# A change to a kernel

A Trainium2 kernel in Tile. Each change is traced through the code before it is run; then its result is given, and at the end why.

## The inputs

From the reference program:

~~~python
D_MODEL = 2048
BATCH = 1
SEQ = 256
DEPTH = 1
GRID_W = 64
CTX_LEN = 256
HEAD_DIM = 128
N_HEADS = D_MODEL // HEAD_DIM
N_KV_HEADS = N_HEADS // 4
WINDOW = 128
BLOCK = 128
C_CONV = D_MODEL
CONV_K = 31
FFN_HIDDEN = -(-8 * D_MODEL // (3 * 256)) * 256
ROPE_BASE = 10000.0
ALPHA = (2.0 * DEPTH) ** 0.25
BETA = (8.0 * DEPTH) ** -0.25
EPS = 1e-6
NEG_INF = -1e30
Q_COLS = N_HEADS * HEAD_DIM
KV_COLS = N_KV_HEADS * HEAD_DIM
OFF_K = Q_COLS
OFF_V = OFF_K + KV_COLS
OFF_GLU = OFF_V + KV_COLS
OFF_GATE = OFF_GLU + 2 * C_CONV
IN_COLS = OFF_GATE + 2 * D_MODEL
kernel_name = 'hybrid_gqa_conformer_dit_layer'
_first_inputs = setup_inputs
_narrow_inputs = setup_inputs
~~~

The reference program's inputs, by name, type and shape:

~~~text
x: float32 [1, 256, 2048]
c: float32 [1, 2048]
ctx: float32 [1, 256, 2048]
c_ctx: float32 [2048]
w_mod: float32 [1, 2048, 12288]
b_mod: float32 [1, 12288]
w_in: float32 [1, 2048, 11264]
attn_sink: float32 [1, 16]
conv_w: float32 [1, 31, 2048]
conv_b: float32 [1, 2048]
conv_norm_g: float32 [1, 2048]
conv_norm_b: float32 [1, 2048]
w_attn_proj: float32 [1, 2048, 2048]
w_conv_proj: float32 [1, 2048, 2048]
w_out: float32 [1, 2048, 2048]
ln1_g: float32 [1, 2048]
ln1_b: float32 [1, 2048]
w_ffn_in: float32 [1, 2048, 11264]
w_ffn_out: float32 [1, 5632, 2048]
ln2_g: float32 [1, 2048]
ln2_b: float32 [1, 2048]
~~~

## The kernel

This version passes the check below. Parts that the changes do not touch are left out, as marked.

~~~python
from contextlib import ExitStack
import numpy as np
import concourse.bass as bass
import concourse.tile as tile
from concourse import mybir
from concourse._compat import with_exitstack
F32 = mybir.dt.float32
F32R = mybir.dt.float32r
AF = mybir.ActivationFunctionType
OP = mybir.AluOpType
AX = mybir.AxisListType
ET = mybir.EngineType
PSUM = bass.MemoryType.PSUM
P = 128
SEQ = 256
D = 2048
KT = D // P
H = 16
HKV = 4
G = H // HKV
DH = 128
NK = 512
FF = 5632
NF = FF // P
TAPS = 31
PAD = TAPS // 2
GRID_W = 64
ALPHA = 2.0 ** 0.25
EPS = 1e-6
NEG = -1e30
SCALE = DH ** -0.5
OFF_K = H * DH
OFF_V = OFF_K + HKV * DH
OFF_A = OFF_V + HKV * DH
OFF_GT = OFF_A + D
OFF_GA = OFF_GT + D
OFF_GC = OFF_GA + D
LOADS = 4
HEAD_LOADS = 5
PIECES = (2, 2, 1, 1, 1)
RAWS = 3
TCKW = {}
SPLITS = 2
URGENT = 2000
BUDGET = (3.1, 2.9, 3.1, 3.1)
ROWS = (60, 35, 0, 45, 50, 70, 60, 25)
LN1_DVE = ((0, 2), ())
LN1_FROM = -1
LN1_TO = 1
LN1_MANUAL = {ET.PE, ET.SP, ET.DVE}
MANUAL = {ET.PE, ET.SP, ET.DVE}
MEMSET = 1
START_GAP = 1
ACT_TAPS = ()
Z_GAP = 4
LAST = 0
ROW_HALF = 1
EXTRA = 0.9
LATE = 5
FO_MAN = -1
LAST_COLS = ((0, 512), (512, 256), (768, 256))
OUT_COLS = (((0, 1024), (1024, 1024)), ((0, 512), (512, 512), (1024, 512), (1536, 256), (1792, 256)))
PE_ROWS = {"g1": 8}
ROW_GAP = 2
# ... lines 65 to 88 left out
def layer(ctx, tc, x, c, cx, c_ctx, w_mod, b_mod, w_in, attn_sink, conv_w, conv_b, conv_norm_g, conv_norm_b,
          w_attn_proj, w_conv_proj, w_out, ln1_g, ln1_b, w_ffn_in, w_ffn_out, ln2_g, ln2_b, consts, out):
    nc = tc.nc
    pe, act, dve, sp = nc.tensor, nc.scalar, nc.vector, nc.sync
    cp = ctx.enter_context(tc.tile_pool(name="cp", bufs=1))
    sb = ctx.enter_context(tc.tile_pool(name="sb", bufs=1))
    pp = ctx.enter_context(tc.tile_pool(name="pp", bufs=1, space=PSUM))
    ctx.enter_context(tc.manual_schedule(engines={ET.PE, ET.SP}))
    def t16(shape, name, dt=F32):
        return sb.tile(shape, dt, name=name, tag="t16", bufs=7)
    def t8(shape, name, dt=F32):
        return sb.tile(shape, dt, name=name, tag="t8", bufs=2)
    def sg(name, shape=(P, 512), dt=F32):
        return sb.tile(list(shape), dt, name=name, tag="sg", bufs=6)
    def small(n, name):
        return sb.tile([P, n], F32, name=name, tag="small" + name, bufs=2)
    def mm(name):
        return pp.tile([P, 512], F32, name=name, tag="mm", bufs=4)
    def aux(name):
        return pp.tile([P, 512], F32, name=name, tag="aux", bufs=2)
    def big(name):
        return pp.tile([P, 2, 512], F32, name=name, tag="big", bufs=1)
    flip = [0, True]
    def copy(o, i):
        flip[0] ^= 1
        if flip[0] or not flip[1]:
            act.activation(o, i, AF.Copy)
        else:
            dve.tensor_copy(o, i)
    def hi_lo(hi, lo, src):
        act.activation(hi, src, AF.Copy)
        dve.tensor_sub(lo, src, hi.bitcast(F32))
    cst = cp.tile([P, 1028], F32, name="cst")
    ident = cst[:, 0:128]
    ones = cst[:, 896:1024]
    sel = cst[:, 1024:1026]
    eps = cst[:, 1026:1027]
    rope_c = cst[:, 128:384].rearrange("p (t d) -> p t d", t=2)
    rope_s = cst[:, 384:640].rearrange("p (t d) -> p t d", t=2)
    masks = cst[:, 640:896].rearrange("p (t d) -> p t d", t=2)
    v1 = cp.tile([P, P], F32, name="v1")
    rows = lambda a: a.rearrange("o (k f) -> (o k) f", f=P)
    cc = cp.tile([32, P], F32, name="cc")
    sp.dma_start(cc[0:16], rows(c))
    sp.dma_start(cc[16:32], rows(c_ctx))
    sp.dma_start(cst[:, 0:128], consts[:, 0:128])
    act.dma_start(cst[:, 128:1028], consts[:, 128:1028])
    v2 = sb.tile([P, 4, P], F32, name="v2", tag="sg", bufs=6)
    cw_rows = conv_w.rearrange("t (k f) -> (t k) f", f=P)
    act.dma_start(v1[0:32], rows(b_mod[:, 0:2 * D]))
    act.dma_start(v2[:, 0:3, :], cw_rows[0:384].rearrange("(i p) f -> p i f", p=P))
    act.dma_start(v2[0:112, 3, :], cw_rows[384:496])
    for i, a in enumerate((conv_b, conv_norm_g, conv_norm_b, ln1_g, ln1_b)):
        act.dma_start(v1[32 + 16 * i:48 + 16 * i], rows(a))
    nsink = cp.tile([P, H], F32, name="nsink")
    sink = cp.tile([P, H], F32, name="sink")
    act.dma_start(sink, bass.AP(tensor=attn_sink.tensor, offset=attn_sink.offset, ap=[[0, P], [1, H]]))
    vT = cp.tile([P, 112], F32, name="vT")
    cwT = cp.tile([P, 496], F32, name="cwT")
    csil = cp.tile([P, KT, 32], F32, name="csil")
    ones_d = cp.tile([P, P], F32, name="ones_d")
    shv = cp.tile([P, KT, 2], F32, name="shv")
    scv = cp.tile([P, KT, 2], F32, name="scv")
    mvx = cp.tile([P, 2, 2], F32, name="mvx")
    rsx = cp.tile([P, 2], F32, name="rsx")
    mvc = cp.tile([P, 2, 2], F32, name="mvc")
    rsc = cp.tile([P, 2], F32, name="rsc")
    mod2 = cp.tile([P, 2, KT], F32, name="mod2")
    AB = cp.tile([P, 2, KT], F32, name="AB")
    conv_bT, cn_gT, cn_bT, ln1_gT, ln1_bT = (vT[:, 32 + 16 * i:48 + 16 * i] for i in range(5))
    def rstd(r, var, tmp):
        dve.tensor_scalar(tmp[0], var, EPS, None, op0=OP.add)
        act.activation(tmp[1], tmp[0], AF.Sqrt)
        dve.reciprocal(r, tmp[1])
        dve.tensor_tensor(tmp[1], r, r, OP.mult)
        dve.scalar_tensor_tensor(tmp[1], tmp[0], -0.5, tmp[1], OP.mult, OP.mult)
        dve.scalar_tensor_tensor(r, tmp[1], 1.5, r, OP.add, OP.mult)
    def row_stats(xt, mv, r, name):
        st = sb.tile([P, 2, 4, 6], F32, name="st" + name, tag="st", bufs=2)
        for t in range(2):
            for q in range(4):
                dve.bn_stats(st[:, t, q, :], xt[:, t, 512 * q:512 * (q + 1)])
            dve.bn_aggr(mv[:, t, :], st[:, t])
        tm = small(4, "rs")
        rstd(r, mv[:, :, 1], (tm[:, 0:2], tm[:, 2:4]))
    units = []
    now = [0, False]
    later = {}
    def defer(f, cost, half=0, d=1):
        if now[1]:
            later.setdefault((now[0] + d, half), []).append((f, cost))
        else:
            f()
    def run_later(half):
        t = 0
        for f, cost in later.pop((now[0], half), ()):
            f()
            t += cost
        return t
    class Unit:
        pass
    def unit(kind, src, work, post=None, shape=(P, 4, 512)):
        u = Unit()
        u.kind, u.src, u.work, u.post, u.shape = kind, src, work, post, list(shape)
        u.after, u.fill, u.extra, u.keep = [], None, 0.0, False
        units.append(u)
        return u
    def wsrc(w, k0, c0, nk=4, ncol=512):
        return w[k0 * P:(k0 + nk) * P, c0:c0 + ncol].rearrange("(k p) n -> p k n", p=P)
    def emit_load(u, i):
        if u.kind in ("call", "f"):
            u.src()
            return
        h = u.shape[1] // 2
        u.raw = []
        for n in range(2):
            raw = sb.tile([P, h, u.shape[2]], F32, name=f"raw{i}{n}", tag="raw", bufs=2 * RAWS)
            sp.dma_start(raw, u.src[:, h * n:h * n + h])
            u.raw.append(raw)
    def emit_split(u, i, half, later=False):
        nk, nc_ = u.shape[1:]
        h = max(1, nk // 2)
        a = h * half
        if half == 0:
            u.hi, u.lo = [], []
            if u.keep:
                u.both = t16([P, 2, nk, nc_], f"hl{i}", F32R)
        if u.keep:
            hi, lo = u.both[:, 0, a:a + h], u.both[:, 1, a:a + h]
        else:
            hi = sb.tile([P, h, nc_], F32R, name=f"hi{i}_{a}", tag="whi", bufs=2 * SPLITS)
            lo = sb.tile([P, h, nc_], F32R, name=f"lo{i}_{a}", tag="wlo", bufs=2 * SPLITS)
        u.hi += [hi[:, k] for k in range(h)]
        u.lo += [lo[:, k] for k in range(h)]
        src = u.raw[half]
        with tc.high_priority(offset=URGENT):
            act.activation(hi, src, AF.Copy)
            if later:
                return lambda: dve.tensor_sub(lo, src, hi.bitcast(F32))
            dve.tensor_sub(lo, src, hi.bitcast(F32))
    def mm_as(ps, xh, xl, k0, u, first, last, toks=(0, 1), nk=4, cols=None):
        for ki in range(nk):
            for i, t in enumerate(toks):
                ts = slice(P * t, P * t + P)
                a, b = xh[:, k0 + ki, ts], xl[:, k0 + ki, ts]
                f, l = first and ki == 0, last and ki == nk - 1
                outs = [(ps[i], slice(0, 512))] if cols is None else \
                    [(ps[i][n], slice(512 * j, 512 * j + 512)) for n, j in enumerate(cols)]
                for o, js in outs:
                    pe.matmul(o, a, u.hi[ki][:, js], start=f, stop=False, skip_group_check=True)
                    pe.matmul(o, a, u.lo[ki][:, js], start=False, stop=False, skip_group_check=True)
                for o, js in outs:
                    pe.matmul(o, b, u.hi[ki][:, js], start=False, stop=l, skip_group_check=True)
    def mm_ws(ps, xh, xl, k0, u, first, last):
        for ct, ki in [(ct, ki) for a in (0, 2) for ct in range(4) for ki in (a, a + 1)]:
            cs = slice(P * ct, P * ct + P)
            o = ps[ct // 2][:, 256 * (ct % 2):256 * (ct % 2) + 256]
            if True:
                k = k0 + ki
                l = last and ki == 3
                pe.matmul(o, u.hi[ki][:, cs], xh[:, k, :], start=first and ki == 0 and ct % 2 == 0, stop=False,
                          skip_group_check=True)
                pe.matmul(o, u.hi[ki][:, cs], xl[:, k, :], start=False, stop=False, skip_group_check=True)
                pe.matmul(o, u.lo[ki][:, cs], xh[:, k, :], start=False, stop=l, skip_group_check=True)
    def chunk(lst, mul, w, c0, x2, post, name, rate=0, late=False):
        st = {}
        held = []
        for q in range(4):
            def work(u, q=q):
                if q == 0:
                    st["ps"] = [mm(f"{name}{i}") for i in range(2)]
                if not late:
                    mul(st["ps"], x2[0], x2[1], 4 * q, u, q == 0, q == 3)
                    return
                held.append(u)
                mul([st["ps"][0]], x2[0], x2[1], 4 * q, u, q == 0, q == 3, (0,))
                if q == 3:
                    post(st["ps"], 0)
                    for n, i in enumerate((2, 3, 0, 1)):
                        mul([st["ps"][1]], x2[0], x2[1], 4 * i, held[i], n == 0, n == 3, (1,))
                        if n == 1:
                            env["low"] = split_next()
                            ln1_rest(0, range(4))
                            env["low"] += split_next()
                    post(st["ps"], 1)
            u = unit("w", wsrc(w, 4 * q, c0), work, (lambda: post(st["ps"])) if q == 3 and not late else None)
            u.keep = late and q < 2
            lst.append(u)
            add_rows(rate)
    class Lazy:
        def __init__(self):
            self.v = [None, None]
        def __getitem__(self, i):
            return self.v[i]
    hT, hcT, aT, yT, mT, h2T = (Lazy() for _ in range(6))
    env = {}
    def load_x(src, name):
        xt = t16([P, 2, D], name)
        for t in range(2):
            sp.dma_start(xt[:, t, :], src[P * t:P * t + P, :])
        env[name] = xt
    def norm_x(name, mv, r):
        xt = env[name]
        row_stats(xt, mv, r, name)
        for t in range(2):
            dve.tensor_scalar(xt[:, t, :], xt[:, t, :], mv[:, t, 0:1], r[:, t:t + 1], op0=OP.subtract, op1=OP.mult)
        xT = t16([P, KT, SEQ], name + "T")
        for k2 in range(KT // 2):
            ps = mm(f"{name}t{k2}").rearrange("p (k s) -> p k s", k=2)
            for i in range(2):
                for t in range(2):
                    k = 2 * k2 + i
                    pe.transpose(ps[:, i, P * t:P * t + P], xt[:, t, P * k:P * k + P], ident)
            act.activation(xT[:, 2 * k2:2 * k2 + 2, :], ps, AF.Copy)
        env[name + "T"] = xT
    def vectors():
        ps = aux("cps")
        pe.transpose(ps[:, 0:32], cc, ident[0:32, 0:32])
        dve.memset(csil, 0.0)
        act.activation(csil[:, :, 0:2], ps[:, 0:32].rearrange("p (s k) -> p k s", s=2), AF.Silu)
    def vectors2():
        ps = mm("vps")
        pe.transpose(ps[:, 0:112], v1[0:112], ident[0:112, 0:112])
        dve.tensor_copy(vT, ps[:, 0:112])
        ps = mm("vps2")
        for i in range(4):
            n = 128 if i < 3 else 112
            pe.transpose(ps[:, P * i:P * i + n], v2[0:n, i, :], ident[0:n, 0:n])
        dve.tensor_copy(cwT, ps[:, 0:496])
        dve.tensor_scalar(nsink, sink, -1.0, None, op0=OP.mult)
        dve.tensor_scalar(ones_d, ones, 1.0 / D, None, op0=OP.mult)
    def mod_head(k0, kind):
        st = {}
        c0 = (0, D)[kind] + P * k0
        def load(q):
            if f"wm{kind}" not in env:
                env[f"wm{kind}"] = t16([P, KT, 2 * P], f"wm{kind}")
            st["w"] = env[f"wm{kind}"]
            sp.dma_start(st["w"][:, 8 * q:8 * q + 8, :], wsrc(w_mod, 8 * q, c0, 8, 2 * P))
        def evac():
            st["a"] = sg(f"moda{k0}{kind}", (P, 2 * P))
            act.activation(st["a"], st["ps"][:, 0:2 * P], AF.Copy)
        def reduce():
            ps = aux(f"modr{k0}{kind}")
            for i in range(2):
                pe.matmul(ps[:, 2 * i:2 * i + 2], st["a"][:, P * i:P * i + P], sel, start=i == 0, stop=i == 1,
                          skip_group_check=True)
            ks = slice(k0, k0 + 2)
            bm = vT[:, 16 * kind + k0:16 * kind + k0 + 2].unsqueeze(2).to_broadcast([P, 2, 2])
            r = ps[:, 0:4].rearrange("p (k s) -> p k s", s=2)
            if kind == 0:
                dve.tensor_tensor(shv[:, ks, :], r, bm, OP.add)
            else:
                dve.scalar_tensor_tensor(scv[:, ks, :], r, 1.0, bm, OP.add, OP.add)
        us = []
        for q in range(2):
            def work(u, q=q):
                if q == 0:
                    st["ps"] = aux(f"mod{k0}{kind}")
                for i in range(8):
                    j = i % 4
                    pe.matmul(st["ps"][32 * j:32 * j + 32, 0:2 * P], csil[:, 8 * q + i, :], st["w"][:, 8 * q + i, :],
                              start=q == 0 and i < 4, stop=q == 1 and i >= 4, skip_group_check=True,
                              tile_position=(0, 32 * j))
            us.append(unit("f", lambda q=q: load(q), work, evac if q == 1 else None))
        return us, reduce
    def modulate(k0):
        if k0 == 0:
            hT.v = [t16([P, KT, SEQ], f"hhi", F32R), t16([P, KT, SEQ], f"hlo", F32R)]
        ks = slice(k0, k0 + 2)
        for s, src in ((1, "ctx"), (0, "x")):
            if s == 0:
                hi, lo = hT[0][:, ks, :], hT[1][:, ks, :]
            else:
                if k0 == 0:
                    env["hc"] = t8([P, 2, 2, 2, SEQ], "hc", F32R)
                hi, lo = (env["hc"][:, k0 // 2 % 2, i] for i in range(2))
            xT = env[src + "T"]
            tmp = sg(f"hm{s}{k0}", (P, 2, SEQ))
            for i in range(2):
                k = k0 + i
                dve.tensor_scalar(tmp[:, i, :], xT[:, k, :], scv[:, k, s:s + 1], shv[:, k, s:s + 1],
                                  op0=OP.mult, op1=OP.add)
            hi_lo(hi, lo, tmp)
    def rope(dst, ps, t):
        v = ps.rearrange("p (h d) -> p h d", h=G)
        dv = dst.rearrange("p (h d) -> p h d", h=G)
        cb = rope_c[:, t, :].unsqueeze(1).to_broadcast([P, G, DH])
        dve.tensor_tensor(dv, v, cb, OP.mult)
        t2 = sg("rope")
        pv = ps.rearrange("p (h a f e) -> p h a f e", h=G, a=2, f=2)
        tv = t2.rearrange("p (h a f e) -> p h a f e", h=G, a=2, f=2)
# ... lines 381 to 384 left out
        dve.tensor_add(dst, dst, t2)
    pieces = []
    def run_pieces(n):
        for _ in range(min(n, len(pieces))):
            pieces.pop(0)()
    def kv_piece(u, k0, i, kind, s):
        k = k0 + i
        if s == 0:
            if k == 0:
                env[f"kv{kind}"] = [mm(f"kv{kind}{t}") for t in range(2)]
            ps, f, l = env[f"kv{kind}"], k == 0, k == KT - 1
            hi, lo = hT[0][:, k, :], hT[1][:, k, :]
        else:
            if i == 0:
                b = env["kvb"] = big(f"kvc{k0}{kind}")
            b = env["kvb"]
            ps, f, l = [b[:, 0, :], b[:, 1, :]], i == 0, i == 1
            hi, lo = (env["hc"][:, k0 // 2 % 2, z, i, :] for z in range(2))
        cs = slice(512 * kind, 512 * kind + 512)
        for t in range(2):
            ts = slice(P * t, P * t + P)
            pe.matmul(ps[t], hi[:, ts], u.hi[i][:, cs], start=f, stop=False, skip_group_check=True)
            pe.matmul(ps[t], hi[:, ts], u.lo[i][:, cs], start=False, stop=False, skip_group_check=True)
            pe.matmul(ps[t], lo[:, ts], u.hi[i][:, cs], start=False, stop=l, skip_group_check=True)
        if s == 1 and i == 1:
            if "kx" not in env:
                env["kx"] = t8([P, 2, 2, 512], "kx")
                kv = t16([P, 4096], "kvt")
                env["kT"] = kv[:, 0:2048].rearrange("p (h k) -> p h k", h=HKV)
                env["v"] = kv[:, 2048:4096].rearrange("p (k f) -> p k f", k=4)
            dst = env["kx"][:, 1] if kind == 0 else env["v"][:, 2:4, :]
            if k0 == 0:
                copy(dst, b)
            else:
                dve.tensor_add(dst, b, dst)
    def kv_unit(k0):
        order = ((0, 1), (0, 0), (1, 1), (1, 0))
        def work(u):
            for kind, s in order:
                for i in range(2):
                    pieces.append(lambda kind=kind, s=s, i=i: kv_piece(u, k0, i, kind, s))
        return unit("w", wsrc(w_in, k0, OFF_K, 2, 1024), work, shape=(P, 2, 1024))
    def kv_rope():
        kr = env["kr"] = env["kx"][:, 0]
        env["kc"] = env["kx"][:, 1]
        for t in range(2):
            act.activation(env["v"][:, t, :], env["kv1"][t], AF.Copy)
        for t in range(2):
            rope(kr[:, t, :], env["kv0"][t], t)
    def kv_finish():
        flip[1] = False
        for s, src in enumerate((env["kr"], env["kc"])):
            for t in range(2):
                ps = aux(f"kt{s}{t}").rearrange("p (h k) -> p h k", h=HKV)
                for h in range(HKV):
                    pe.transpose(ps[:, h, :], src[:, t, DH * h:DH * h + DH], ident)
                copy(env["kT"][:, :, 256 * s + P * t:256 * s + P * t + P], ps)
    def q_post(j, ps):
        if j == 0:
            s1, s2 = t16([P, 4096], "scr1"), t8([P, 2048], "scr2")
            env["p"] = s1[:, 0:2048].rearrange("p (h k) -> p h k", h=G)
            env["pT"] = s1[:, 2048:4096].rearrange("p (k q) -> p k q", k=4)
            env["qT"] = s2[:, 0:1024].rearrange("p (h s) -> p h s", h=G)
            env["qr"] = s2[:, 1024:2048].rearrange("p (t f) -> p t f", t=2)
            env["at"] = t16([P, H, SEQ], "at")
        for t in range(2):
            defer(lambda t=t: rope(env["qr"][:, t, :], ps[t], t), 2.4, 1)
    def q_transpose():
        for h2 in range(2):
            ps = aux("qt").rearrange("p (h s) -> p h s", h=2)
            for i in range(2):
                for t in range(2):
                    h = 2 * h2 + i
                    pe.transpose(ps[:, i, P * t:P * t + P], env["qr"][:, t, DH * h:DH * h + DH], ident)
            copy(env["qT"][:, 2 * h2:2 * h2 + 2, :], ps)
    def scores(j, b, h2):
        ps = big(f"s{j}{b}{h2}")
        p = env["p"]
        for i in range(2):
            pe.matmul(ps[:, i, :], env["qT"][:, 2 * h2 + i, P * b:P * b + P], env["kT"][:, j, :], start=True, stop=True)
        sm = small(10, "sm")
        ks = slice(P * (1 - b), P * (1 - b) + P)
        h0 = G * j + 2 * h2
        def first():
            dve.tensor_tensor(ps[:, :, ks], ps[:, :, ks], masks[:, b, :].unsqueeze(1).to_broadcast([P, 2, P]), OP.add)
            dve.tensor_reduce(sm[:, 0:2], ps, axis=AX.X, op=OP.max)
            dve.scalar_tensor_tensor(sm[:, 2:4], sm[:, 0:2], -SCALE, nsink[:, h0:h0 + 2], OP.mult, OP.min)
            dve.tensor_add(sm[:, 4:6], sink[:, h0:h0 + 2], sm[:, 2:4])
            for i in range(2):
                act.activation(p[:, 2 * h2 + i, :], ps[:, i, :], AF.Exp, bias=sm[:, 2 + i:3 + i], scale=SCALE,
                               accum_out=sm[:, 6 + i:7 + i])
            act.activation(sm[:, 4:6], sm[:, 4:6], AF.Exp)
        def second():
            dve.tensor_add(sm[:, 6:8], sm[:, 6:8], sm[:, 4:6])
            dve.reciprocal(sm[:, 8:10], sm[:, 6:8])
            for i in range(2):
                act.activation(p[:, 2 * h2 + i, :], p[:, 2 * h2 + i, :], AF.Copy, scale=sm[:, 8 + i:9 + i])
        defer(first, 1.9)
        defer(second, 0.2, 0, 2)
    def p_transpose(h2):
        for h in (2 * h2, 2 * h2 + 1):
            ps = aux(f"pt{h}").rearrange("p (k q) -> p k q", k=4)
            for kt in range(4):
                pe.transpose(ps[:, kt, :], env["p"][:, h, P * kt:P * kt + P], ident)
            copy(env["pT"][:, :, P * h:P * h + P], ps)
    def p_values(j, b):
        ps = mm("pv")
        for kt in range(4):
            pe.matmul(ps, env["v"][:, kt, DH * j:DH * j + DH], env["pT"][:, kt, :], start=kt == 0, stop=kt == 3)
        pv = ps.rearrange("p (h q) -> p h q", h=G)
        hs, qs = slice(G * j, G * j + G), slice(P * b, P * b + P)
        copy(env["at"][:, hs, qs], pv)
    def split_attn():
        aT.v = [t16([P, H, SEQ], "ahi", F32R), t16([P, H, SEQ], "alo", F32R)]
        for q in range(4):
            ks = slice(4 * q, 4 * q + 4)
            defer(lambda ks=ks: hi_lo(aT[0][:, ks, :], aT[1][:, ks, :], env["at"][:, ks, :]), 1.15, q % 2, 1 + q // 2)
    rows_start = {}
    def mod_row(name, c0):
        n = PE_ROWS.get(name, 0)
        def place(k):
            k -= KT - n
            return k // (n // 4), 4 - n // 4 + k % (n // 4)
        def start():
            acc = t8([P, D], name)
            env[name] = acc
            (nc.gpsimd if MEMSET else dve).memset(acc, 0.0)
            act.dma_start(acc[0:1, :], b_mod[:, c0:c0 + D])
        rows_start[name] = start
        def work(u, k):
            acc = env[name]
            for n in range(2):
                a = acc[:, D // 2 * n:D // 2 * n + D // 2]
                dve.scalar_tensor_tensor(a, u.raw[n].rearrange("p a b -> p (a b)"), csil[:, k, 0:1], a, OP.mult,
                                         OP.add)
        def work_pe(u, k):
            j, q = place(k)
            ps = aux(f"{name}p{k}")
            for i in range(4):
                pe.matmul(ps[32 * i:32 * i + 32, :], csil[:, 4 * q + i, :], u.raw[i // 2][:, i % 2, :], start=True, stop=True,
                          skip_group_check=True, tile_position=(0, 32 * i))
            a = env[name][:, 512 * j:512 * j + 512]
            defer(lambda: dve.tensor_add(a, ps, a), 0.6)
        def make(k):
            if k >= KT - n:
                j, q = place(k)
                return unit("p", wsrc(w_mod, 4 * q, c0 + 512 * j), lambda u: work_pe(u, k))
            return unit("m", w_mod[k * P:(k + 1) * P, c0:c0 + D].rearrange("p (a b) -> p a b", a=4),
                        lambda u: work(u, k))
        return make
    def mod_bcast(name):
        acc = env[name]
        def piece(j):
            ps = aux(name + f"b{j}")
            js = slice(512 * j, 512 * j + 512)
            pe.matmul(ps, ones, acc[:, js], start=True, stop=True)
            act.activation(acc[:, js], ps, AF.Copy)
        return [lambda j=j: piece(j) for j in range(4)]
    def mod_cols(name, dst):
        acc = env[name]
        def piece(j):
            ps = aux(name + f"c{j}").rearrange("p (k s) -> p k s", k=4)
            for i in range(4):
                k = 4 * j + i
                pe.transpose(ps[:, i, :], acc[:, P * k:P * k + P], ident)
            defer(lambda: dve.tensor_reduce(dst[:, 4 * j:4 * j + 4], ps, axis=AX.X, op=OP.add), 0.6)
        return [lambda j=j: piece(j) for j in range(4)]
    end_of_slot = []
    env["glu_done"] = 0
    def gt_post(j, ps):
        env[f"sg{j}"] = []
        for i in range(2):
            s = sg(f"gt{j}{i}")
            act.activation(s, ps[i], AF.Sigmoid)
            env[f"sg{j}"].append(s)
# ... lines 560 to 568 left out
        def mul():
            for i in range(2):
                dve.tensor_tensor(u[:, 2 * i:2 * i + 2, PAD:PAD + SEQ], ps[i].rearrange("p (k s) -> p k s", k=2),
                                  env[f"sg{j}"][i].rearrange("p (k s) -> p k s", k=2), OP.mult)
            env["glu_done"] = j + 1
        defer(mul, 1.2)
    def conv(j):
        y, u, k0 = env["y"], env["u"][j % 3], 4 * j
        taps = list(range(TAPS))
        held = None
        while taps or held:
# ... lines 580 to 592 left out
            if taps:
                tap = taps.pop(0)
                for ct in range(4):
# ... lines 596 to 602 left out
                    yield 0.4
    def col_sum(src, t):
        for i in range(2):
            ks = slice(4 * i, 4 * i + 4)
            dve.tensor_add(t[:, ks, :], src[:, ks, :], src[:, 8 + 4 * i:12 + 4 * i, :])
            yield 1.14
        for n in (4, 2, 1):
            dve.tensor_add(t[:, 0:n, :], t[:, 0:n, :], t[:, n:2 * n, :])
            yield 0.06 + 0.27 * n
    def col_mean(t, name):
        ps = aux(name)[:, 0:SEQ]
        pe.matmul(ps, ones_d, t[:, 0, :], start=True, stop=True)
        env[name] = ps
# ... lines 616 to 650 left out
        def scale(q):
            ks = slice(4 * q, 4 * q + 4)
            dve.tensor_tensor(y[:, ks, :], y[:, ks, :], r.unsqueeze(1).to_broadcast([P, 4, SEQ]), OP.mult)
            for k in range(4 * q, 4 * q + 4):
                act.activation(y[:, k, :], y[:, k, :], AF.Silu, bias=cn_bT[:, k:k + 1], scale=cn_gT[:, k:k + 1])
# ... lines 656 to 667 left out
    def run_background(budget):
        credit[0] = min(credit[0] + budget, budget + 1)
        while credit[0] > 0:
            cost = next(bg, None)
            if cost is None:
                credit[0] = 0.0
                return
            credit[0] -= cost
    def finish_background():
        for _ in bg:
            for f in end_of_slot:
                f()
            end_of_slot.clear()
    def ap_post(j, ps):
        if j == 0:
            env["m1"] = t16([P, KT, SEQ], "m1")
        for i in range(2):
            def mul(i=i, ks=slice(4 * j + 2 * i, 4 * j + 2 * i + 2)):
                dve.tensor_tensor(env["m1"][:, ks, :].rearrange("p k s -> p (k s)"), ps[i], env[f"sga{j}"][i], OP.mult)
            defer(mul, 0.6)
    def gc_post(j, ps):
        if j == 0:
            env["gc"] = t16([P, KT, SEQ], "gc")
        for i in range(2):
            ks = slice(4 * j + 2 * i, 4 * j + 2 * i + 2)
            act.activation(env["gc"][:, ks, :].rearrange("p k s -> p (k s)"), ps[i], AF.Sigmoid)
# ... lines 694 to 697 left out
            def merge(i=i, ks=slice(4 * j + 2 * i, 4 * j + 2 * i + 2)):
                g = env["gc"][:, ks, :].rearrange("p k s -> p (k s)")
                m = env["m1"][:, ks, :].rearrange("p k s -> p (k s)")
                dve.tensor_tensor(g, ps[i], g, OP.mult)
                dve.tensor_add(m, m, g)
            def parts(ks=slice(4 * j + 2 * i, 4 * j + 2 * i + 2)):
                hi_lo(mT[0][:, ks, :], mT[1][:, ks, :], env["m1"][:, ks, :])
            defer(merge, 1.2, 0)
            defer(parts, 0.6, 1)
    def reload_x():
        load_x(x, "z")
    def renorm_x():
        z = env["z"]
        for t in range(2):
            defer(lambda t=t: dve.tensor_scalar(z[:, t, :], z[:, t, :], mvx[:, t, 0:1], rsx[:, t:t + 1],
                                                op0=OP.subtract, op1=OP.mult), 1.2, t, Z_GAP)
    def residual(z, c0, nc_, ps, g, t, st=None, alpha=ALPHA):
        js = slice(c0, c0 + nc_)
        tmp = sg(f"res{t}", (P, nc_))
        dve.tensor_tensor(tmp, ps, g[:, js], OP.mult)
        if alpha is None:
            dve.tensor_add(z[:, t, js], z[:, t, js], tmp)
        else:
            dve.scalar_tensor_tensor(z[:, t, js], z[:, t, js], alpha, tmp, OP.mult, OP.add)
        if st is not None:
            w = D // st.shape[2]
            for q in range(c0 // w, (c0 + nc_) // w):
                dve.bn_stats(st[:, t, q, :], z[:, t, w * q:w * q + w])
    def wo_post(j, ps, t=None):
        if j == 0:
            env["st1"] = sb.tile([P, 2, 4, 6], F32, name="st1", tag="st", bufs=2)
        if t is None:
            for i in range(2):
                defer(lambda i=i: residual(env["z"], 512 * j, 512, ps[i], env["g1"], i, env["st1"]), 1.8, i)
        else:
            residual(env["z"], 512 * j, 512, ps[t], env["g1"], t, env["st1"])
            ln1(t)
    def aggr(st, t):
        mv, r, tm = small(2, "mv"), small(1, "r"), small(2, "rs1")
        dve.bn_aggr(mv, st[:, t])
        rstd(r, mv[:, 1:2], (tm[:, 0:1], tm[:, 1:2]))
        return mv, r
    def ln1(t):
        z = env["z"]
        mv, r = aggr(env["st1"], t)
        if t == 0:
            h2T.v = [t16([P, KT, SEQ], "h2hi", F32R), t16([P, KT, SEQ], "h2lo", F32R)]
        for q in range(4):
            hs = slice(512 * q, 512 * q + 512)
            dve.tensor_scalar(z[:, t, hs], z[:, t, hs], mv[:, 0:1], r, op0=OP.subtract, op1=OP.mult)
        if t == 1:
            for q in range(4):
                env["low"].pop(0)()
                ln1_rest(1, (q,))
# ... lines 752 to 770 left out
    def ab():
        dve.scalar_tensor_tensor(AB[:, 0, :], mod2[:, 1, :], 1.0, ln1_gT, OP.add, OP.mult)
        dve.scalar_tensor_tensor(AB[:, 1, :], mod2[:, 1, :], 1.0, ln1_bT, OP.add, OP.mult)
        dve.tensor_add(AB[:, 1, :], AB[:, 1, :], mod2[:, 0, :])
        env["ab"] = True
    def bcast_rows(a, b, name):
        t = t16([P, 2, D], name)
        for i, s in enumerate((a, b)):
            act.dma_start(t[:, i, :], bass.AP(tensor=s.tensor, offset=s.offset, ap=[[0, P], [1, D]]))
        env[name] = t
    def x_new(t):
        z, l = env["z"], env["ln1"]
        dve.tensor_tensor(z[:, t, :], z[:, t, :], l[:, 0, :], OP.mult)
        dve.tensor_tensor(z[:, t, :], z[:, t, :], l[:, 1, :], OP.add)
    def hidden(k):
        return env["hid"][k // KT][:, k % KT, :]
    def fg_post(j, ps):
        if j == 0:
            env["hid"] = [t16([P, KT, SEQ], f"hid{i}") for i in range(3)]
        env[f"sgf{j}"] = []
        for i in range(2):
            s = sg(f"fg{j}{i}")
            act.activation(s, ps[i], AF.Silu)
            env[f"sgf{j}"].append(s)
    def fu_post(j, ps):
        for i in range(2):
            k = 4 * j + 2 * i
            o = env["hid"][k // KT][:, k % KT:k % KT + 2, :].rearrange("p k s -> p (k s)")
            dve.tensor_tensor(o, ps[i], env[f"sgf{j}"][i], OP.mult)
    def ffn_out_unit(hf, q):
        nq = NF // 2
        first, last, late = q == 0, q == nq - 1, hf == 1 and q >= nq - LATE
        k = 2 * q
        def work(u):
            if first:
                if hf == 0:
                    env["fo0"] = [[mm(f"fo0{t}{j}") for j in range(2)] for t in range(2)]
                else:
                    b = big("fo1")
                    env["fo1"] = [[b[:, 0, :], b[:, 1, :]], [aux("fo10"), aux("fo11")]]
            fo = env[f"fo{hf}"]
            if late:
                i = q - (nq - LATE)
                if i == 0:
                    env["held"] = []
                    env["hr"] = [t8([P, 2, 4, SEQ], "hr0", F32R)]
                if i == 2:
                    env["hr"].append(t16([P, 2, 2 * LATE - 4, SEQ], "hr1", F32R))
                b, n = (env["hr"][0], 2 * i) if i < 2 else (env["hr"][1], 2 * i - 4)
                hr = [b[:, s, n:n + 2, :] for s in range(2)]
            else:
                hr = [sg(f"hr{hf}{q}{i}", (P, 2, SEQ), F32R) for i in range(2)]
            hi_lo(hr[0], hr[1], env["hid"][k // KT][:, k % KT:k % KT + 2, :])
            if not late:
                if hf == 1 and q == nq - LATE - 1:
                    mm_as(fo[:1], hr[0], hr[1], 0, u, False, False, (0,), nk=2, cols=(0, 1))
                    mm_as([[fo[1][0]]], hr[0], hr[1], 0, u, False, False, (1,), nk=2, cols=(0,))
                    mm_as([[fo[1][1]]], hr[0], hr[1], 0, u, False, True, (1,), nk=2, cols=(1,))
                    return
                mm_as(fo, hr[0], hr[1], 0, u, first, last, nk=2, cols=(0, 1))
                return
            env["held"].append((u, hr))
            if i == 1:
                residual(env["z"], 1536, 512, fo[1][1], env["g2"], 1)
            mm_as(fo[:1], hr[0], hr[1], 0, u, first, last, (0,), nk=2, cols=(0, 1))
            if last:
                for j in range(2):
                    fo_res(1, 0, j)
                ln2(0)
                for c0, n in LAST_COLS:
                    cs = slice(c0, c0 + n)
                    o = fo[1][0] if c0 == 0 else mm(f"fol{c0}")[:, 0:n]
                    for v, h in env["held"]:
                        for ki in range(2):
                            ts = slice(P, 2 * P)
                            f, l = c0 > 0 and v is env["held"][0][0] and ki == 0, v is u and ki == 1
                            pe.matmul(o, h[0][:, ki, ts], v.hi[ki][:, cs], start=f, stop=False,
                                      skip_group_check=True)
                            pe.matmul(o, h[0][:, ki, ts], v.lo[ki][:, cs], start=False, stop=False,
                                      skip_group_check=True)
                            pe.matmul(o, h[1][:, ki, ts], v.hi[ki][:, cs], start=False, stop=l,
                                      skip_group_check=True)
                    residual(env["z"], 1024 + c0, n, o, env["g2"], 1, env["st2"], ALPHA if c0 == 0 else None)
                ln2(1)
        u = unit("w", wsrc(w_ffn_out, k, 1024 * hf, 2, 1024), work, shape=(P, 2, 1024))
        u.keep = late and q < nq - 2
        return u
    def fo_res(hf, t, j):
        if "st2" not in env:
            env["st2"] = sb.tile([P, 2, 8, 6], F32, name="st2", tag="st2", bufs=1)
        residual(env["z"], 1024 * hf + 512 * j, 512, env[f"fo{hf}"][t][j], env["g2"], t, env["st2"])
    def ln2(t):
# ... lines 863 to 865 left out
        def first(q):
            hs = slice(512 * q, 512 * q + 512)
            dve.scalar_tensor_tensor(z[:, t, hs], z[:, t, hs], mv[:, 0:1], l[:, 0, hs], OP.subtract, OP.mult)
        dve.bn_aggr(mv, env["st2"][:, t])
        dve.tensor_scalar(a, mv[:, 1:2], EPS, None, op0=OP.add)
        act.activation(b, a, AF.Sqrt)
        first(0)
        dve.reciprocal(r, b)
# ... lines 874 to 889 left out
    def plan_start(name):
        plan.extend([rows_start[name]] + [None] * START_GAP)
        due[1] = len(plan)
    plan_start("g1")
    def add_rows(rate):
        due[0] += rate
        due[1] -= 1
        if plan:
            f = plan.pop(0)
            if f:
                units[-1].after.append(f)
        if due[0] >= 100 and due[1] < 0 and rows_left and (rows_left[0][0] != "g2" or "ffn" in env):
            due[0] -= 100
            n, k = rows_left.pop(0)
            rows_make[n](k)
            if k == KT - 1:
                if n == "g1":
                    plan_start("sh2")
                plan.extend([None] * ROW_GAP + [lambda f=f, n=n: later_done(n, f) for f in range(5)])
                if n in ("sh2", "sc2"):
                    plan_start("sc2" if n == "sh2" else "g2")
    pieces_of = {}
    def later_done(n, i):
        if n not in pieces_of:
            pieces_of[n] = rows_done[n]()
        if i < len(pieces_of[n]):
            pieces_of[n][i]()
    def call(f):
        return unit("call", lambda: None, lambda u: f())
    call(vectors)
    unit("call", lambda: load_x(x, "x"), lambda u: None)
    unit("call", lambda: load_x(cx, "ctx"), lambda u: vectors2())
    call(lambda: norm_x("x", mvx, rsx))
    for gi in range(KT // 2):
        us, red0 = mod_head(2 * gi, 0)
        if gi == 0:
            call(lambda: norm_x("ctx", mvc, rsc))
        us1, red1 = mod_head(2 * gi, 1)
        us = us + us1
        for i, u in enumerate(us):
            u.after.append(lambda i=i: run_pieces(PIECES[i]))
        us1[0].after.append(red0)
        def end(gi=gi, red1=red1):
            run_pieces(PIECES[4])
            red1()
            run_pieces(100)
            modulate(2 * gi)
        call(end)
        kv_unit(2 * gi)
    HEAD = len(units)
    call(lambda: run_pieces(100))
    call(kv_rope)
    call(lambda: dve.memset(csil[:, :, 1:2], 0.0))
    glu, qs, pairs, gcu, cpu, wou, ffn, fo = ([] for _ in range(8))
    def glu_chunk(j, rate):
        chunk(glu, mm_ws, w_in, OFF_GT + 512 * j, hT, lambda ps: gt_post(j, ps), f"gt{j}", rate)
        chunk(glu, mm_ws, w_in, OFF_A + 512 * j, hT, lambda ps: a_post(j, ps), f"a{j}", rate)
    for j in range(3):
        glu_chunk(j, ROWS[min(j, 1)])
    for j in range(4):
        chunk(qs, mm_as, w_in, 512 * j, hT, lambda ps, j=j: q_post(j, ps), f"q{j}", ROWS[2])
    glu_chunk(3, ROWS[2])
    def ga(j):
        chunk(pairs, mm_ws, w_in, OFF_GA + 512 * j, hT, lambda ps: gt_post(f"a{j}", ps), f"ga{j}", ROWS[3])
    def ap(j):
        chunk(pairs, mm_ws, w_attn_proj, 512 * j, aT, lambda ps: ap_post(j, ps), f"ap{j}", ROWS[3])
    for f, j in ((ga, 0), (ap, 0), (ga, 1), (ap, 1), (ga, 2), (ap, 2), (ga, 3), (ap, 3)):
        f(j)
    for j in range(4):
        chunk(gcu, mm_ws, w_in, OFF_GC + 512 * j, hT, lambda ps, j=j: gc_post(j, ps), f"gc{j}", ROWS[4])
    for j in range(4):
        if j == 3:
            unit("call", lambda: load_x(x, "z"), lambda u: renorm_x())
        chunk(cpu, mm_ws, w_conv_proj, 512 * j, yT, lambda ps, j=j: cp_post(j, ps), f"cp{j}", ROWS[5])
    for j in range(4):
        chunk(wou, mm_as, w_out, 512 * j, mT, lambda ps, t=None, j=j: wo_post(j, ps, t), f"wo{j}", ROWS[6],
              late=j == 3)
    assert rows_left[0] == ("g2", 0) , (rows_left[0], due)
    env["ffn"], due[0] = True, 0
    for j in range(11):
        chunk(ffn, mm_ws, w_ffn_in, 512 * j, h2T, lambda ps, j=j: fg_post(j, ps), f"fg{j}", ROWS[7] if j else 0)
        chunk(ffn, mm_ws, w_ffn_in, FF + 512 * j, h2T, lambda ps, j=j: fu_post(j, ps), f"fu{j}", ROWS[7] if j else 0)
    for hf in range(2):
        for q in range(NF // 2):
            fo.append(ffn_out_unit(hf, q))
    glu[0].after.append(kv_finish)
    seq = qs + glu[24:] + pairs
    todo = [[] for _ in range(32)]
# ... lines 978 to 985 left out
    for u, t in zip(seq, todo):
        for n, f, a in sorted(t, key=lambda x: x[0]):
            u.after.append(lambda f=f, a=a: f(*a))
            u.extra += (3.5, 1.7, 1.8, 1.8)[n]
    seq[24].after.append(split_attn)
    for us, n in ((glu[8:24], 0), (qs + glu[24:], 1), (pairs, 2), (gcu, 3)):
        for u in us:
            u.fill = n
    pairs[-1].after.append(lambda: env.update(ap_done=True))
    gcu[-1].after.append(lambda: finish_background())
    ffn[8].after.append(lambda: bcast_rows(ln1_g, ln1_b, "ln1"))
    ffn[16].after.append(lambda: x_new(0))
    ffn[18].after.append(lambda: x_new(1))
    fo[1].after.append(lambda: bcast_rows(ln2_g, ln2_b, "ln2"))
    for i in range(4):
        fo[NF // 2 + 1 + 2 * i].after.append(lambda i=i: fo_res(0, i // 2, i % 2))
    state = {"split": 0}
    def split_next():
        n = state["split"]
        state["split"] += 1
        return [emit_split(units[n], n, h, True) for h in range(2)]
    loaded = ahead = 0
    mid = ExitStack()
    for i, u in enumerate(units):
        if u is glu[8] and MANUAL:
            mid.enter_context(tc.manual_schedule(engines=MANUAL))
            now[1] = True
        if u is (cpu[0], wou[0], wou[12], ffn[0])[LAST] and MANUAL:
            mid.close()
            now[1] = False
            for h in sorted(later):
                for f, _ in later[h]:
                    f()
            later.clear()
        if u is wou[LN1_FROM]:
            mid.enter_context(tc.manual_schedule(engines=LN1_MANUAL))
        if u is ffn[LN1_TO]:
            mid.close()
        if u is fo[FO_MAN]:
            mid.enter_context(tc.manual_schedule(engines=LN1_MANUAL))
        while loaded < len(units) and (loaded <= i or ahead < (HEAD_LOADS if loaded < HEAD else LOADS)):
            emit_load(units[loaded], loaded)
            ahead += units[loaded].kind != "call"
            loaded += 1
        ahead -= u.kind != "call"
        split = max(state["split"], i)
        halves = []
        while u is not wou[-1] and split < loaded and (u.kind not in "mp" or not now[1]) and (
                sum(v.kind == "w" for v in units[i:split]) < SPLITS if now[1] else split < i + SPLITS):
            if units[split].kind == "w":
                halves += [(units[split], split, 0), (units[split], split, 1)]
            split += 1
        state["split"] = split
        spent = 0.0
        for h in range(2):
            for v in halves[:1] if h == 0 else halves[1:]:
                emit_split(*v)
            if u.kind == "w":
                spent += run_later(h)
            if h == ROW_HALF and now[1] and u.kind == "w" and i + 1 < loaded and units[i + 1].kind == "m":
                units[i + 1].work(units[i + 1])
                units[i + 1].work = lambda u: None
                spent += 2.3
        if u.fill is not None:
            fill[0] = u.fill
            run_background(BUDGET[u.fill] + u.extra * EXTRA - spent)
        with tc.high_priority(offset=0 if u.kind == "m" else URGENT):
            u.work(u)
            if u.post:
                u.post()
            for f in u.after + end_of_slot:
                f()
            end_of_slot.clear()
        now[0] += u.kind == "w"
    mid.close()
_INS = ['x', 'c', 'ctx', 'c_ctx', 'w_mod', 'b_mod', 'w_in', 'attn_sink', 'conv_w', 'conv_b', 'conv_norm_g',
        'conv_norm_b', 'w_attn_proj', 'w_conv_proj', 'w_out', 'ln1_g', 'ln1_b', 'w_ffn_in', 'w_ffn_out', 'ln2_g',
        'ln2_b']
_OUT = (SEQ, D)
def kernel(**inputs):
# ... lines 1066 to 1069 left out
    for name in _INS:
        a = np.ascontiguousarray(inputs[name])
        a = a.reshape(a.shape[1:]) if a.ndim == 3 else a.reshape(1, -1) if a.ndim == 1 else a
        arrays[f"in_{name}_dram"] = a
        args.append(nc.dram_tensor(f"in_{name}_dram", a.shape, F32, kind="ExternalInput").ap())
    arrays["consts_dram"] = constants()
    args.append(nc.dram_tensor("consts_dram", arrays["consts_dram"].shape, F32, kind="ExternalInput").ap())
    args.append(nc.dram_tensor("out_0_dram", _OUT, F32, kind="ExternalOutput").ap())
# ... lines 1078 to 1082 left out
~~~

## The check

Each version is built for the chip and then run in the instruction-level simulator with its race detector on. The run must end, and the outputs must be finite and agree with the reference within bounds. A version can fail by a data race, a semaphore race, a deadlock, NaN or inf, wrong values, a read of memory that it has not written, or a refusal by the build. The simulator fills memory that was never written with NaN and refuses most reads of bytes that still belong to an earlier tile. Tile gives a tile its slot at its first write; tiles of one tag take their slots in the order in which the code first writes them, while other ready work may be reordered; a deadlock over slots is found when the kernel is built.

## Change 1, to the kernel above

~~~diff
--- before.py
+++ after.py
@@ -37,7 +37,11 @@
 OFF_GC = OFF_GA + D
 LOADS = 4
 HEAD_LOADS = 5
-PIECES = (2, 2, 1, 1, 1)
+HEAD_SPLIT = 3
+HEAD_MAN = 1
+PIECES = {0: (3, 2, 2, 1, 0), 1: (1, 1, 2, 1, 1), 7: (3, 2, 2, 0, 0)}
+V3 = (4, 0)
+V4 = (4, 2)
 RAWS = 3
 TCKW = {}
 SPLITS = 2
@@ -133,16 +137,9 @@
     sp.dma_start(cc[16:32], rows(c_ctx))
     sp.dma_start(cst[:, 0:128], consts[:, 0:128])
     act.dma_start(cst[:, 128:1028], consts[:, 128:1028])
-    v2 = sb.tile([P, 4, P], F32, name="v2", tag="sg", bufs=6)
-    cw_rows = conv_w.rearrange("t (k f) -> (t k) f", f=P)
-    act.dma_start(v1[0:32], rows(b_mod[:, 0:2 * D]))
-    act.dma_start(v2[:, 0:3, :], cw_rows[0:384].rearrange("(i p) f -> p i f", p=P))
-    act.dma_start(v2[0:112, 3, :], cw_rows[384:496])
-    for i, a in enumerate((conv_b, conv_norm_g, conv_norm_b, ln1_g, ln1_b)):
-        act.dma_start(v1[32 + 16 * i:48 + 16 * i], rows(a))
     nsink = cp.tile([P, H], F32, name="nsink")
     sink = cp.tile([P, H], F32, name="sink")
-    act.dma_start(sink, bass.AP(tensor=attn_sink.tensor, offset=attn_sink.offset, ap=[[0, P], [1, H]]))
+    act.dma_start(v1[0:32], rows(b_mod[:, 0:2 * D]))
     vT = cp.tile([P, 112], F32, name="vT")
     cwT = cp.tile([P, 496], F32, name="cwT")
     csil = cp.tile([P, KT, 32], F32, name="csil")
@@ -308,9 +305,23 @@
         act.activation(csil[:, :, 0:2], ps[:, 0:32].rearrange("p (s k) -> p k s", s=2), AF.Silu)
     def vectors2():
         ps = mm("vps")
-        pe.transpose(ps[:, 0:112], v1[0:112], ident[0:112, 0:112])
-        dve.tensor_copy(vT, ps[:, 0:112])
-        ps = mm("vps2")
+        pe.transpose(ps[:, 0:32], v1[0:32], ident[0:32, 0:32])
+        dve.tensor_copy(vT[:, 0:32], ps[:, 0:32])
+    def load_vectors():
+        v2 = env["v2"] = sb.tile([P, 4, P], F32, name="v2", tag="sg", bufs=6)
+        cw_rows = conv_w.rearrange("t (k f) -> (t k) f", f=P)
+        for i, a in enumerate((conv_b, conv_norm_g, conv_norm_b, ln1_g, ln1_b)):
+            act.dma_start(v1[16 * i:16 * i + 16], rows(a))
+        act.dma_start(v2[:, 0:3, :], cw_rows[0:384].rearrange("(i p) f -> p i f", p=P))
+        act.dma_start(v2[0:112, 3, :], cw_rows[384:496])
+        act.dma_start(sink, bass.AP(tensor=attn_sink.tensor, offset=attn_sink.offset, ap=[[0, P], [1, H]]))
+    def vectors3():
+        ps = aux("vps3")
+        pe.transpose(ps[:, 0:80], v1[0:80], ident[0:80, 0:80])
+        dve.tensor_copy(vT[:, 32:112], ps[:, 0:80])
+    def vectors4():
+        v2 = env["v2"]
+        ps = aux("vps2")
         for i in range(4):
             n = 128 if i < 3 else 112
             pe.transpose(ps[:, P * i:P * i + n], v2[0:n, i, :], ident[0:n, 0:n])
@@ -918,26 +929,35 @@
         return unit("call", lambda: None, lambda u: f())
     call(vectors)
     unit("call", lambda: load_x(x, "x"), lambda u: None)
-    unit("call", lambda: load_x(cx, "ctx"), lambda u: vectors2())
+    unit("call", lambda: load_x(cx, "ctx"), lambda u: None)
     call(lambda: norm_x("x", mvx, rsx))
     for gi in range(KT // 2):
         us, red0 = mod_head(2 * gi, 0)
         if gi == 0:
-            call(lambda: norm_x("ctx", mvc, rsc))
+            call(lambda: (norm_x("ctx", mvc, rsc), vectors2()))
         us1, red1 = mod_head(2 * gi, 1)
         us = us + us1
         for i, u in enumerate(us):
-            u.after.append(lambda i=i: run_pieces(PIECES[i]))
+            u.after.append(lambda i=i, n=PIECES.get(gi, PIECES[0]): run_pieces(n[i]))
         us1[0].after.append(red0)
         def end(gi=gi, red1=red1):
-            run_pieces(PIECES[4])
+            run_pieces(PIECES.get(gi, PIECES[0])[4])
             red1()
-            run_pieces(100)
             modulate(2 * gi)
+        if gi == 2:
+            us[0].after.append(load_vectors)
+        if gi == V3[0]:
+            us[V3[1]].after.append(vectors3)
+        if gi == V4[0]:
+            us[V4[1]].after.append(vectors4)
         call(end)
         kv_unit(2 * gi)
     HEAD = len(units)
     call(lambda: run_pieces(100))
+    if V3[0] > 7:
+        call(vectors3)
+    if V4[0] > 7:
+        call(vectors4)
     call(kv_rope)
     call(lambda: dve.memset(csil[:, :, 1:2], 0.0))
     glu, qs, pairs, gcu, cpu, wou, ffn, fo = ([] for _ in range(8))
@@ -1006,7 +1026,11 @@
         return [emit_split(units[n], n, h, True) for h in range(2)]
     loaded = ahead = 0
     mid = ExitStack()
+    if HEAD_MAN:
+        mid.enter_context(tc.manual_schedule(engines=MANUAL))
     for i, u in enumerate(units):
+        if i == HEAD and HEAD_MAN:
+            mid.close()
         if u is glu[8] and MANUAL:
             mid.enter_context(tc.manual_schedule(engines=MANUAL))
             now[1] = True
@@ -1030,8 +1054,8 @@
         ahead -= u.kind != "call"
         split = max(state["split"], i)
         halves = []
-        while u is not wou[-1] and split < loaded and (u.kind not in "mp" or not now[1]) and (
-                sum(v.kind == "w" for v in units[i:split]) < SPLITS if now[1] else split < i + SPLITS):
+        while u is not wou[-1] and split < (min(loaded, HEAD) if i < HEAD - 1 else loaded) and (u.kind not in "mp" or not now[1]) and (
+                sum(v.kind == "w" for v in units[i:split]) < SPLITS if now[1] else split < i + (SPLITS if i >= HEAD else HEAD_SPLIT)):
             if units[split].kind == "w":
                 halves += [(units[split], split, 0), (units[split], split, 1)]
             split += 1
~~~

### Trace

1. The diff, in order:
   - Constants: `PIECES` becomes a dict; `HEAD_SPLIT`, `HEAD_MAN`, `V3` and `V4` are new.
   - Setup: the loads of `v2`, of `v1[32:112]` and of `sink` go; `v1[0:32]` (b_mod) stays.
   - `vectors2` handles 32 rows in tag mm. `load_vectors` fills `v1[0:80]`, `v2` (tag sg) and `sink`. `vectors3` and `vectors4` take tag aux.
   - Head: `vectors2` moves behind `norm_x("ctx")`; `run_pieces(100)` before `modulate` goes; the new functions are hung on groups 2 and 4.
   - Loop: a manual schedule covers PE, SP and DVE until `HEAD`; the split lookahead becomes 3, clipped to `HEAD`.

2. vT columns 0:32. The first reader is `red0` of group 0, in `us1[0].after`. Does its writer come first? Group 0 lists u0, u1, `call(lambda: (norm_x("ctx", mvc, rsc), vectors2()))`, u2, u3. `red0` hangs on u2, so `dve.tensor_copy(vT[:, 0:32], ps[:, 0:32])` precedes it. Kind 1 reads `vT[:, 16 + k0...]`, inside the 32 columns.

3. v1 rewritten. `act.dma_start(v1[16 * i:16 * i + 16], ...)` for i = 0..4 writes rows 0..79, over b_mod rows that the vps transpose reads in group 0. Both accesses name the tile `v1`, so the write-after-read is tracked. `vectors3` transposes rows 0..79 with `ident[0:80, 0:80]` and copies 80 columns to `vT[:, 32:112]`. Row 0 is conv_b and lands in column 32, where `conv_bT` starts; ln1_b rows 64..79 land in 96..111. The five names line up.

4. v2, cwT, nsink, ones_d and sink. `v2` is written after u0 of group 2 and read in `vectors4` after u2 of group 4; rows 112.. of slice 3 are neither written nor read. `vectors4` keeps the tail that writes `cwT`, `nsink` and `ones_d`. Their printed users (`scores`, `col_mean`) and the conv work run after `HEAD`. `sink` is loaded in group 2, ahead of `nsink`.

5. Can `v2`, held for two groups, starve tag sg? The tag has 6 slots; a group takes moda0, moda1 and two hm tiles. From `v2` to `vectors4` come 4 tiles in group 2, 4 in group 3, and moda0 of group 4. Strict rotation would give moda1 of group 3 (the sixth after `v2`) the slot of `v2`, and PE would wait before reaching `vectors4`. Is the allocation a rotation? Slots are taken from a free pool. The t16 tiles agree: after `hlo` come, among others, kvt, scr1, at, ahi, alo, m1 and gc, and gc is written while the gc chunks still multiply by `hT`. Five other slots suffice for four short-lived tiles per group.

6. mm banks, 4 slots. kv0 takes 2 and kv1 takes 2 until `kv_rope`. vps is allocated in group 0, before the first kv piece in group 1, and is released by the vT copy. The later transposes use aux, so no fifth mm tile is asked for.

7. aux, 2 slots. After u0 of group 4 the bank `mod80` is open until u1's evac; vps3 takes the other slot once the earlier modr has been read. After u2 the open bank is `mod81`; the after list is pieces, `red0`, `vectors4`. modr80 is consumed by the DVE write of `shv`, traced before vps2, so its slot frees in order. vps2 writes 496 of 512 fp32 columns, within one bank.

8. Pieces. Each kv unit appends 8. Group 1 runs 1+1+2+1+1 = 6 and leaves 2. Group 2 starts with 10, runs 3+2+2+1 = 8 and leaves 2; groups 3 to 6 do the same. Group 7 runs 7 of 10 and leaves 3; kv(7) adds 8, and `run_pieces(100)` at `HEAD` clears 11 before `kv_rope`. Every piece runs once and in list order, so the start at k = 0 and the stop at k = 15 keep their places.

9. Does `modulate` overwrite an `hc` half still wanted? `hc` has halves `k0 // 2 % 2`. The two leftovers in the middle groups are kind 1, s = 0, which read `hT` only. Before modulate(14), which writes half 1, the leftovers are (1,1) i=1 and the two (1,0) pieces of kv(6); the first reads half 0. That half is not written again.

10. big, 1 slot. Piece i=0 opens it and i=1 drains it; another s=1 pair never comes between. In group 1 the first pair is spread over u0 and u1, and no other big user exists in the head. `env["kvb"]` stays valid for the leftover i=1 of kv(6), since the next s=1 i=0 comes behind it. Its partial sums lie in two banks that no other group touches.

11. whi/wlo, 4 slots each, 2 per kv unit. Does lookahead 3 request a slot before its old readers are traced? kv(g) sits at b+5, so its split goes out at i = b+3. For g = 2 that is u3; by then 7 pieces have run, the first two being kv(0)'s last. So kv(0)'s slots have all their readers in front of the split. kv(7) at its u3 needs kv(5)'s slots; kv(5)'s last two pieces ran in u0. At HEAD−1 the limit HEAD+2 reaches calls only; glu[0], at HEAD+3, splits at i = HEAD+2, after the final pieces. The third unit of lookahead therefore asks for no occupied slot that depends on later work.

12. raw, 6 slots. Splitting one unit earlier only frees raws sooner. glu[2]'s load in group 7 comes in the end call, behind kv(7)'s split at u3. The wm loads keep their places: each half is reloaded after its matmuls are traced.

13. DVE in program order through the head. Can it wait on something behind itself? Split subtractions wait for ACT's hi and raw DMAs that are traced earlier; reductions wait for PE results traced earlier; hm tiles find sg slots by step 5. t16 peaks at wm0, wm1, xT, ctxT, hhi, hlo and kvt = 7 of 7, the peak the kernel had. t8 holds `hc` and `kx` only. `mid.close()` at `HEAD` followed by re-entry at glu[8] is ordinary `ExitStack` use.

14. Engine legality. DMAs write SBUF, DVE copies PSUM to SBUF in fp32, and transposes write fp32 PSUM. Parts of `conv` and the conv norm are left out, but their inputs are filled before them. The riskiest new access is the long-held `v2` in tag sg, closed by free-pool slots; next is the deferred kv readers against new hi/lo tiles, closed by the two pieces run at u0 before the split at u3. No failing access is found; the forecast is that the version passes.

Verdict before the run: it passes the check (chance of passing: 85 in 100).

### Result

The version passed the check.

## Why change 1 passed

A near version deadlocked:

~~~text
DeadlockException: Deadlock detected!
Tile ctxt0_310 (needed by I-311, InstMatmult from kernel.py::298) is waiting for a slot of tag 'mm' of pool 'pp' (bufs=4); all of that tag's slots are held by kv00_247, kv01_248, kv10_261, kv11_262.
If the tiles on a line above must be live at the same time, raise bufs= for their tag or give some of them another tag.
  line 1111, in kernel: with tile.TileContext(nc, **TCKW) as tc:
~~~

From that version to this one (the hunks that bear on the fault; 2 others are left out):

~~~diff
--- before.py
+++ after.py
@@ -40,7 +40,7 @@
 HEAD_SPLIT = 3
 HEAD_MAN = 1
-PIECES = {0: (2, 2, 2, 1, 1), 1: (0, 1, 1, 1, 1), 7: (2, 2, 2, 1, 1)}
-FIRST_RUN = 4
-CTX_AT = 1
+PIECES = {0: (3, 2, 2, 1, 0), 1: (1, 1, 2, 1, 1), 7: (3, 2, 2, 0, 0)}
+V3 = (4, 0)
+V4 = (4, 2)
 RAWS = 3
 TCKW = {}
@@ -430,21 +429,11 @@
             else:
                 dve.tensor_add(dst, b, dst)
-    def kv_pieces(u, k0, order):
-        for kind, s in order:
-            for i in range(2):
-                pieces.append(lambda kind=kind, s=s, i=i: kv_piece(u, k0, i, kind, s))
     def kv_unit(k0):
+        order = ((0, 1), (0, 0), (1, 1), (1, 0))
         def work(u):
-            if k0 == 0:
-                env["kv0u"] = u
-                kv_pieces(u, 0, ((0, 0), (1, 0)))
-                run_pieces(FIRST_RUN)
-            else:
-                kv_pieces(u, k0, ((0, 1), (0, 0), (1, 1), (1, 0)))
+            for kind, s in order:
+                for i in range(2):
+                    pieces.append(lambda kind=kind, s=s, i=i: kv_piece(u, k0, i, kind, s))
         return unit("w", wsrc(w_in, k0, OFF_K, 2, 1024), work, shape=(P, 2, 1024))
-    def start_ctx():
-        norm_x("ctx", mvc, rsc)
-        modulate(0, (1,))
-        kv_pieces(env["kv0u"], 0, ((0, 1), (1, 1)))
     def kv_rope():
         kr = env["kr"] = env["kx"][:, 0]
@@ -941,13 +930,12 @@
     call(vectors)
     unit("call", lambda: load_x(x, "x"), lambda u: None)
-    call(lambda: (norm_x("x", mvx, rsx), vectors2()))
+    unit("call", lambda: load_x(cx, "ctx"), lambda u: None)
+    call(lambda: norm_x("x", mvx, rsx))
     for gi in range(KT // 2):
         us, red0 = mod_head(2 * gi, 0)
+        if gi == 0:
+            call(lambda: (norm_x("ctx", mvc, rsc), vectors2()))
         us1, red1 = mod_head(2 * gi, 1)
         us = us + us1
-        if gi == 1:
-            at = units.index(us[CTX_AT])
-            call(start_ctx)
-            units.insert(at, units.pop())
         for i, u in enumerate(us):
             u.after.append(lambda i=i, n=PIECES.get(gi, PIECES[0]): run_pieces(n[i]))
~~~

The tightest place is tag `mm`, with `bufs=4`. The accumulators `kv00`, `kv01`, `kv10` and `kv11` take all four slots at k == 0 and keep them until `kv_rope`, behind `HEAD`. Any `mm` tile that PE must write in between can get no slot.

Here `call(lambda: (norm_x("ctx", mvc, rsc), vectors2()))` stands in group 0, ahead of the first `kv_unit`. The eight `ctxt` banks and `vps` therefore come before any kv piece, and the later `vps3` and `vps2` use `aux`.

The near version deferred the context. `kv_unit(0)` queued `((0, 0), (1, 0))` and called `run_pieces(FIRST_RUN)` with 4, which opened all four accumulators at once. `start_ctx`, inserted at `CTX_AT = 1` in group 1, then called `norm_x("ctx", mvc, rsc)`, whose first bank is the `ctxt0_310` of the message, waiting behind exactly those four holders. The matmuls that finish them stand behind that transpose in PE's manual order, so the wait closes a cycle.

The deciding rule, that a tile waits for a free slot of its tag, is stated by the message; the holders' lifetime comes from the code. The build stopped, so no program reached a chip.

The trace in hindsight. The forecast was right. Step 6 decided it for tag `mm`: it gave the four kv accumulators their four slots until `kv_rope` and placed `vps` ahead of them. It left out the eight `ctxt` banks of `norm_x("ctx")`, the users that broke the near version, so its "no fifth mm tile is asked for" was reached without them; the order of the `call` supports it. Step 14 ranked `v2` and the hi/lo splits as riskiest and did not name this. The pass settles that the slots of `sg`, `aux`, `whi` and `raw` suffice at build. Steps 4 and 14 leaned on left-out parts of `conv` and the norm.

To carry over. When work is moved across the first write of long-lived accumulators, count every tile of their tag written before their release, including those inside called helpers such as `norm_x`, in the fixed order of the engine that writes them.
